# A change to a kernel

A Trainium2 kernel in raw Bass. Each change is traced through the code before it is run; then its result is given, and at the end why.

## The inputs

From the reference program:

~~~python
D_MODEL = 1024
BATCH = 1
SEQ = 128
DEPTH = 1
DEC_BATCH = 1
DEC_SEQ = 1024
PAST_LEN = 128
GRID_W = 64
H_A = 8
N_A = 64
D_A = H_A * N_A
H_B = 8
N_B = 64
D_B = H_B * N_B
LORA_W = 64
LORA_A = 64
LORA_G = 128
D_A_COLS = 3 * D_A + LORA_W + LORA_A + LORA_G
D_IN = D_A_COLS + 3 * D_B
WIN_R = 8
WIN_C = 16
N_EXPERTS = 16
EC_FACTOR = 2
D_EXPERT = 2816
RMS_EPS = 1e-6
GN_EPS = 64e-5
ATTN_SCALE = N_B ** -0.5
NEG_INF = -1e30
kernel_name = 'hybrid_rwkv7_natten_ec_diffusion_step'
_drawn_inputs = setup_inputs
def setup_inputs(seed: int = 0) -> dict:
    key = jax.random.key(seed)
    ks = jax.random.split(key, 40)
    nrm = lambda i, shape, s: jax.random.normal(ks[i], shape, jnp.float32) * s
    return {
        'x_prompt': nrm(0, (BATCH, SEQ, D_MODEL), 1.0),
        'x_sample': nrm(1, (DEC_BATCH, DEC_SEQ, D_MODEL), 1.0),
        'cache_na_k': nrm(2, (DEC_BATCH, DEPTH, PAST_LEN, H_B, N_B), 1.0),
        'cache_na_v': nrm(3, (DEC_BATCH, DEPTH, PAST_LEN, H_B, N_B), 1.0),
        'state_rwkv': nrm(4, (DEC_BATCH, DEPTH, 2, H_A, N_A, N_A), 0.5),
        'c': nrm(5, (DEC_BATCH, D_MODEL), 1.0),
        'c_ctx': nrm(6, (D_MODEL,), 1.0),
        'final_norm_g': 1.0 + nrm(7, (D_MODEL,), 0.05),
        'norm1_g': 1.0 + nrm(8, (DEPTH, D_MODEL), 0.05),
        'norm2_g': 1.0 + nrm(9, (DEPTH, D_MODEL), 0.05),
        'w_mod': nrm(10, (DEPTH, D_MODEL, 6 * D_MODEL), D_MODEL ** -0.5),
        'b_mod': nrm(11, (DEPTH, 6 * D_MODEL), 0.01),
        'w_in': nrm(12, (DEPTH, D_MODEL, D_IN), D_MODEL ** -0.5),
        'mu_prev': jax.random.uniform(ks[13], (DEPTH, D_A_COLS), jnp.float32, 0.0, 0.5),
        'mu_next': jax.random.uniform(ks[14], (DEPTH, D_A_COLS), jnp.float32, 0.0, 0.5),
        'w0': nrm(15, (DEPTH, 2, D_A), 0.5),
        'w_up': nrm(16, (DEPTH, 2, LORA_W, D_A), LORA_W ** -0.5),
        'a0': nrm(17, (DEPTH, 2, D_A), 0.5),
        'a_up': nrm(18, (DEPTH, 2, LORA_A, D_A), LORA_A ** -0.5),
        'g_up': nrm(19, (DEPTH, LORA_G, D_A), LORA_G ** -0.5),
        'k_k': 0.85 + nrm(20, (DEPTH, D_A), 0.05),
        'k_a': 1.0 + nrm(21, (DEPTH, D_A), 0.05),
        'r_k': nrm(22, (DEPTH, H_A, N_A), 0.1),
        'gn_g': 1.0 + nrm(23, (DEPTH, D_A), 0.05),
        'gn_b': nrm(24, (DEPTH, D_A), 0.01),
        'rpb': nrm(25, (DEPTH, H_B, 2 * WIN_R - 1, 2 * WIN_C - 1), 0.1),
        'w_out': nrm(26, (DEPTH, D_MODEL, D_MODEL), D_MODEL ** -0.5),
        'router': nrm(27, (DEPTH, D_MODEL, N_EXPERTS), D_MODEL ** -0.5),
        'e_gate': nrm(28, (DEPTH, N_EXPERTS, D_MODEL, D_EXPERT), D_MODEL ** -0.5),
        'e_up': nrm(29, (DEPTH, N_EXPERTS, D_MODEL, D_EXPERT), D_MODEL ** -0.5),
        'e_down': nrm(30, (DEPTH, N_EXPERTS, D_EXPERT, D_MODEL), D_EXPERT ** -0.5),
    }
def setup_inputs(seed=0):
    import zlib
    import numpy as np
    out = dict(_drawn_inputs(seed))
    spreads = {}
    factors = {'state_rwkv': 6.437, 'b_mod': 2.846, 'gn_g': 2.879, 'gn_b': 23.551, 'rpb': 3.77}
    for name, (base, spread) in spreads.items():
        noise = np.random.default_rng([zlib.crc32(name.encode()), seed]).standard_normal(out[name].shape)
        drawn = base * np.exp(spread * noise) if base else spread * noise
        out[name] = __import__('jax').numpy.asarray(drawn.astype(out[name].dtype))
    for name, factor in factors.items():
        out[name] = (out[name] * factor).astype(out[name].dtype)
    return out
~~~

## The kernel

This version passes the check below. Parts that the changes do not touch are left out, as marked.

~~~python
from contextlib import ExitStack
import concourse.bass as bass
from concourse import mybir
F32 = mybir.dt.float32
BF16 = mybir.dt.bfloat16
I32 = mybir.dt.int32
U32 = mybir.dt.uint32
ALU = mybir.AluOpType
ACT = mybir.ActivationFunctionType
AX = mybir.AxisListType
P = 128
D = 1024
KD = D // P
NS = 1024
NP = 128
NT = NS + NP
TILES = NT // P
HEADS = 8
HN = 64
DA = HEADS * HN
PAIRS = HEADS // 2
ACOLS = 3 * DA + 256
DIN = ACOLS + 3 * DA
GRID = 64
# ... lines 25 to 37 left out
PIECES = [(0, 512), (512, 512), (1024, 128)]
# ... lines 39 to 41 left out
class Chip:
# ... lines 43 to 45 left out
        self.bank = [ctx.enter_context(nc.psum_tensor(f"bank{i}", [P, 512], F32)) for i in range(8)]
    def sb(self, name, shape, dt=F32, ctx=None):
        return (ctx or self.ctx).enter_context(self.nc.sbuf_tensor(name, shape, dt))
    def sem(self, name):
        self.sems.append(self.nc.alloc_semaphore(name))
        return self.sems[-1]
    def hold(self, eng, sem, value):
        eng.wait_ge(sem, value)
        eng.sem_inc(self.passed, 1)
# ... lines 55 to 60 left out
    def __init__(self, eng, sem, chip=None):
        self.eng, self.sem, self.base, self.count, self.chip = eng, sem, 0, 0, chip
# ... lines 63 to 76 left out
    return bass.AP(tensor=ap.tensor, offset=row * P, ap=[[P, n], [1, P]])
def modulation(K, A):
    nc = K.nc
    CH = 512
    WB = 4
    NCH = 6 * D // CH
    ctx = ExitStack()
    with ctx:
# ... lines 85 to 87 left out
        sig = K.sb("cond_sig", [P, 16], ctx=ctx)
# ... lines 89 to 97 left out
        w_in = [K.sem(f"m_w_in{i}") for i in range(WB)]
# ... lines 99 to 109 left out
        with nc.Block() as block:
# ... lines 111 to 197 left out
            def _(act):
                act.wait_ge(vec_ok, 1)
                nc.scalar.activation(sig[:, :], K.vecT[:, V_C:V_C + 16], ACT.Sigmoid).then_inc(sig_ok, 1)
            @block.tensor
            def _(pe):
# ... lines 203 to 206 left out
                for c in range(NCH):
                    pe.wait_ge(w_in[c % WB], 16 * (c // WB + 1))
# ... lines 209 to 220 left out
def norm1(K, A):
    nc = K.nc
    ctx = ExitStack()
    with ctx:
# ... lines 225 to 229 left out
        sq_ok = K.sem("n1_sumsq")
# ... lines 231 to 237 left out
        with nc.Block() as block:
            @block.sync
            def _(sp):
                for i in range(TILES):
                    if i >= 3:
                        sp.wait_ge(xn_ok, i - 2)
                    src = A["x_sample"][0, i * P:(i + 1) * P, :] if i < 8 else A["x_prompt"][0, :, :]
                    sp.dma_start(xt[i % 3][:, :], src).then_inc(x_in[i % 3], 16)
            @block.scalar
            def _(act):
                def squares(i):
                    act.wait_ge(x_in[i % 3], 16 * (i // 3 + 1))
                    nc.scalar.activation(junk[:, :], xt[i % 3][:, :], ACT.Square,
                                         accum_out=ss[:, 0, i:i + 1]).then_inc(sq_ok, 1)
                    act.wait_ge(ms_ok, i + 1)
                    nc.scalar.activation(ss[:, 1, i:i + 1], ss[:, 2, i:i + 1], ACT.Sqrt).then_inc(rt_ok, 1)
                squares(0)
                for i in range(TILES):
# ... lines 256 to 259 left out
                    for k in range(4, 8):
                        last = nc.scalar.activation(K.hT[:, k, i * P:(i + 1) * P],
                                                    K.bank[4 + i % 4][:, (k - 4) * P:(k - 3) * P], ACT.Identity,
                                                    scale=K.s1[:, k, s:s + 1], bias=K.modT[:, SH1 * 8 + k, s:s + 1])
                    last.then_inc(a_ok, 1)
            @block.vector
            def _(dve):
                def normalise(i):
                    dve.wait_ge(sq_ok, i + 1)
                    nc.vector.tensor_scalar(ss[:, 2, i:i + 1], ss[:, 0, i:i + 1], 1.0 / D, EPS, ALU.mult,
                                            ALU.add).then_inc(ms_ok, 1)
                    dve.wait_ge(rt_ok, i + 1)
                    nc.vector.reciprocal(ss[:, 0, i:i + 1], ss[:, 1, i:i + 1]).then_inc(rc_ok, 1)
# ... lines 273 to 290 left out
            def _(pe):
                for i in range(TILES):
                    pe.wait_ge(xn_ok, i + 1)
                    if i >= 4:
                        pe.wait_ge(d_ok, i - 3)
                        pe.wait_ge(a_ok, i - 3)
                    for k in range(KD):
                        last = nc.tensor.transpose(K.bank[(0 if k < 4 else 4) + i % 4][:, (k % 4) * P:(k % 4 + 1) * P],
                                                   xn[i % 2][:, k * P:(k + 1) * P], K.ident[:, :])
                        if k % 4 == 3:
                            last.then_inc(t_ok, 1)
def rwkv(K, A):
    nc = K.nc
    ctx = ExitStack()
    PW = NT + 3
# ... lines 306 to 311 stand in the diff
            return K.sb("r_" + name, shape, dt, ctx=ctx)
        wblk = [sb(f"w{i}", [P, KD, P]) for i in range(2)]
        lora = sb("lora", [P, NT])
        sigg = sb("sigg", [P, NT])
        wup = [sb(f"wup{d}", [P, P]) for d in range(2)]
        gup = sb("gup", [P, P])
        pv = sb("pairvec", [P, 15])
        pc = sb("pairconst", [P, 4])
        lc = sb("loraconst", [P, 2])
        raw = sb("raw", [P, PW])
        r, k, v, kk, kds, t0, t1, sig, aa = (sb(n, [P, NT]) for n in
                                             ("r", "k", "v", "kk", "kds", "t0", "t1", "sig", "aa"))
        R, Q, B, KB = ([sb(f"{n}{d}", [P, NT]) for d in range(2)] for n in "RQBK")
# ... lines 325 to 335 left out
        S = [sb(f"S{d}", [P, P]) for d in range(2)]
        ST = [sb(f"ST{d}", [P, P]) for d in range(2)]
        bank = K.bank
        def sem(name):
            return K.sem("r_" + name)
        w_in = [sem(f"w_in{i}") for i in range(2)]
        up_in, st_in = sem("up_in"), sem("state_in")
        proj = sem("projected")
        rawd = sem("raw_copied")
# ... lines 345 to 357 stand in the diff
        mm, mm_ok, w0_ok = sem("M_psum"), sem("M_ok"), sem("W0_ok")
        xt, xt_ok, pps, p_ok = sem("XT_psum"), sem("XT_ok"), sem("PV_psum"), sem("PV_ok")
        ups, u_ok, ops, o_ok = sem("U_psum"), sem("U_ok"), sem("Y_psum"), sem("Y_ok")
# ... lines 361 to 367 stand in the diff
            return g if g == 8 or d == 0 else 7 - g
        with nc.Block() as block:
            @block.sync
            def _(sp):
# ... lines 372 to 382 stand in the diff
                        sp.dma_start(wup[d][HN:P, :], A["a_up"][0, d, :, bass.ds(p * P, P)]).then_inc(up_in, 16)
                    sp.dma_start(gup[:, :], A["g_up"][0, :, bass.ds(p * P, P)]).then_inc(up_in, 16)
                    for d in range(2):
                        for h in range(2):
# ... lines 387 to 392 stand in the diff
                            sp.dma_start(A["new_s"][0, 0, d, bass.ds(p * 2 + h, 1), :, :]
                                         .rearrange("a v k -> (a v) k"),
                                         ST[d][h * HN:(h + 1) * HN, h * HN:(h + 1) * HN]).then_inc(st_st, 16)
# ... lines 396 to 407 stand in the diff
                                                start=True, stop=True)
                    return last
# ... lines 410 to 445 stand in the diff
                            return p * (GR * per) + (g * per + i)
                        for d in range(2):
                            at = chunk_of(d, g) * P
                            for q, src in enumerate((Q[d], B[d], KB[d], v)):
# ... lines 450 to 452 left out
                        if g:
                            pe.wait_ge(o_ok, gv(2, 0))
# ... lines 455 to 537 left out
                            nc.tensor.matmul(bank[4 + d][:, 0:P], tok[d][:, 2, :], tok[d][:, 3, :],
                                             start=False, stop=True).then_inc(sps, 1)
                    pe.wait_ge(s_ok, p * NG + NG)
# ... lines 541 to 555 stand in the diff
                    for c, (at, m) in enumerate(PIECES):
                        dst = at + SAMPLE if at < NS else PROMPT
                        last = nc.scalar.activation(raw[:, dst:dst + m], bank[first + c][:, 0:m], ACT.Copy)
                    last.then_inc(rawd, 1)
                def full(out, first, func, **kw):
                    for c, (at, m) in enumerate(PIECES):
                        last = nc.scalar.activation(out[:, at:at + m], bank[first + c][:, 0:m], func, **kw)
# ... lines 563 to 568 stand in the diff
                act.wait_ge(shifted, 2)
                nc.scalar.activation(lora[0:HN, :], lora[0:HN, :], ACT.Tanh).then_inc(lora_ok, 1)
                act.wait_ge(proj, 2)
# ... lines 572 to 592 stand in the diff
                        nc.scalar.activation(B[d][:, :], t0[:, :], ACT.Exp, scale=DECAY)
# ... lines 594 to 599 stand in the diff
                        for d in range(2):
                            act.wait_ge(tr, gv(2, d + 1))
                            nc.scalar.activation(flat(tok[d][:, :, :]), bank[6 + d][:, :], ACT.Copy).then_inc(tr_ok, 1)
                        for lev in range(1, LV + 1):
                            for d in range(2):
                                act.wait_ge(tps, gv(2 * LV, 2 * (lev - 1) + d + 1))
                                dst = T[d] if lev == 1 else W[d]
                                nc.scalar.activation(flat(dst[:, :, :]), bank[4 + d][:, 0:2 * P],
                                                     ACT.Copy).then_inc(tt_ok, 1)
                        act.wait_ge(xt, gv(2, 2))
                        for d in range(2):
                            nc.scalar.activation(XT[d][:, :], bank[6][:, d * P:(d + 1) * P],
                                                 ACT.Copy).then_inc(xt_ok, 1)
                        for d in range(2):
                            act.wait_ge(ops, gv(2, d + 1))
# ... lines 615 to 626 stand in the diff
                V = nc.vector
                V.memset(raw[:, :], 0.0).then_inc(shifted, 1)
                V.memset(ST[0][:, :], 0.0)
                V.memset(ST[1][:, :], 0.0).then_inc(pair_ok, 1)
                link(V.tensor_tensor(lc[:, :], K.vecT[:, V_MUPL:V_MUPL + 2], K.vecT[:, V_MUNL:V_MUNL + 2], ALU.add))
                link(V.tensor_scalar(lc[:, :], lc[:, :], -1.0, 1.0, ALU.mult, ALU.add))
                def shift(out, c0, mp, mn):
                    for s, at, n in ((SAMPLE, 0, NS), (PROMPT, NS, NP)):
                        last = V.tensor_scalar(out[:, at:at + n], raw[:, s:s + n], c0, None, ALU.mult)
                    link(last)
                    for s, at, n in ((SAMPLE, 0, NS), (PROMPT, NS, NP)):
                        last = V.scalar_tensor_tensor(out[:, at:at + n], raw[:, s - 1:s - 1 + n], mp,
                                                      out[:, at:at + n], ALU.mult, ALU.add)
                    link(last)
                    for s, at, n in ((SAMPLE, 0, NS), (PROMPT, NS, NP)):
                        last = V.scalar_tensor_tensor(out[:, at:at + n], raw[:, s + 1:s + 1 + n], mn,
                                                      out[:, at:at + n], ALU.mult, ALU.add)
                    last.then_inc(shifted, 1)
                for i, out in enumerate((lora, sigg)):
                    dve.wait_ge(rawd, i + 1)
                    shift(out, lc[:, i:i + 1], K.vecT[:, V_MUPL + i:V_MUPL + i + 1],
# ... lines 648 to 650 left out
                with dve.Fori(0, PAIRS) as p:
                    link.enter(p, VL)
                    link(V.tensor_copy(pv[:, :], K.vecT[:, 0:60].rearrange("p (v q) -> p v q", q=PAIRS)
# ... lines 654 to 672 stand in the diff
                            link(V.tensor_tensor(t1[:, :], sig[:, :], t0[:, :], ALU.subtract))
                            link(V.tensor_tensor(wide(t1), wide(t1), tot(t0, P - 1).broadcast_to([P, TILES, P]), ALU.add))
                            cs, mi, to = t1, P // 2, 0
                        else:
                            cs, mi, to = t0, P // 2 - 1, P - 1
                        V.tensor_copy(mid[:, d, 0, :].unsqueeze(2), tot(cs, mi))
                        link(V.tensor_tensor(mid[:, d, 1, :].unsqueeze(2), tot(cs, to), tot(cs, mi), ALU.subtract))
                        if d == 0:
                            link(V.tensor_tensor(mid[:, d, 1, 0:7], mid[:, d, 1, 0:7], mid[:, d, 0, 1:8], ALU.add))
                        else:
                            link(V.tensor_tensor(mid[:, d, 1, 1:8], mid[:, d, 1, 1:8], mid[:, d, 0, 0:7], ALU.add))
# ... lines 684 to 702 stand in the diff
                        c = chunk_of(d, 0)
                        V.tensor_scalar(S[d][:, :], bank[6][:, d * P:(d + 1) * P], e1[:, d, c:c + 1], None,
                                        ALU.mult).then_inc(s_ok, 1)
                    for g in range(GR):
                        def gv(per, i, g=g):
                            return p * (GR * per) + (g * per + i)
# ... lines 709 to 713 left out
                        for d in range(2):
# ... lines 715 to 719 left out
                            V.tensor_tensor(W[d][:, :, :], W[d][:, :, :],
                                            K.ident[:, :].unsqueeze(1).broadcast_to([P, 2, P]), ALU.add).then_inc(w0_ok, 1)
# ... lines 722 to 739 left out
                        for d in range(2):
                            c = chunk_of(d, g)
                            dve.wait_ge(sps, gv(2, d + 1))
                            if g == GR - 2:
                                V.memset(S[d][:, :], 0.0).then_inc(s_ok, 1)
                                continue
                            V.tensor_scalar(S[d][:, :], S[d][:, :], e12[:, d, c:c + 1], None, ALU.mult)
# ... lines 747 to 773 stand in the diff
                    link.leave(PAIRS)
def attention(K, A):
# ... lines 776 to 789 left out
    with ctx:
        def sb(name, shape, dt=F32):
            return K.sb("t_" + name, shape, dt, ctx=ctx)
        def sem(name):
            return K.sem("t_" + name)
        wblk = [sb(f"w{i}", [P, KD, P]) for i in range(3)]
# ... lines 796 to 808 left out
        bank = K.bank
        w_in = [sem(f"w_in{i}") for i in range(3)]
        c_in = sem("cache_in")
        rp_in, sp_ok, tab_in, tab_ok, tab_base = sem("rpb_in"), sem("spread_ok"), sem("tab_in"), sem("tab_ok"), sem("prow_ok")
        proj, t_ps, t_ok = sem("proj"), sem("tok_psum"), sem("tok_ok")
# ... lines 814 to 818 left out
        o_ps, o_ok = sem("O_psum"), sem("O_ok")
        pair_ok = sem("pair_ok")
        w_in_v = A["w_in"].rearrange("l (k p) n -> p (l k) n", p=P)
# ... lines 822 to 827 left out
        with nc.Block() as block:
            @block.sync
            def _(sp):
# ... lines 831 to 837 left out
                with sp.Fori(0, PAIRS) as p:
                    sp.wait_ge(proj, p * 3 + 1)
                    for i in range(3):
                        sp.dma_start(wblk[i][:, :, :], w_in_v[:, :, bass.ds(p * P + (ACOLS + i * DA), P)])\
                          .then_inc(w_in[i], 16)
                    K.hold(sp, pair_ok, p + 1)
                    sp.dma_start(ckrow[:, :], A["cache_na_k"].rearrange("a b t h n -> (a b t) (h n)")
                                 [:, bass.ds(p * P, P)]).then_inc(c_in, 16)
                    sp.dma_start(cv[:, :], A["cache_na_v"].rearrange("a b t h n -> (a b t) (h n)")
                                 [:, bass.ds(p * P, P)]).then_inc(c_in, 16)
# ... lines 848 to 861 left out
            def _(pool):
                link = Link(pool, g_chain, K)
                pool.memset(prow[:, :], 0.0).then_inc(tab_base, 1)
                with pool.Fori(0, PAIRS) as p:
                    link.enter(p, 9)
                    K.hold(pool, tab_in, p * 64 + 64)
                    for half in range(2):
                        rows = slice(half * GRID, (half + 1) * GRID)
# ... lines 870 to 889 left out
            def _(pe):
                with pe.Fori(0, PAIRS) as p:
                    pe.wait_ge(pair_ok, p + 1)
                    for i in range(3):
# ... lines 894 to 896 left out
                        first = 0 if i != 1 else 3
# ... lines 898 to 970 left out
            def _(act):
                with act.Fori(0, PAIRS) as p:
# ... lines 973 to 992 left out
                    def normalised(i):
# ... lines 994 to 996 left out
                        nc.scalar.activation(pr[i % 3][:, 0:n], pr[i % 3][:, 0:n], ACT.Copy,
                                             scale=st[:, 2, i:i + 1]).then_inc(n_ok, 1)
# ... lines 999 to 1021 left out
            def _(dve):
# ... lines 1023 to 1027 left out
                with dve.Fori(0, PAIRS) as p:
# ... lines 1029 to 1069 left out
                    def reciprocal(i):
                        dve.wait_ge(e_ok, p * NU + (i + 1))
                        V.reciprocal(st[:, 2, i:i + 1], st[:, 1, i:i + 1]).then_inc(r_ok, 1)
# ... lines 1073 to 1088 left out
    return bass.AP(tensor=K.dram["mod_rows"].tensor, offset=(2 * KD * part + s) * P, ap=[[0, P], [2 * P, KD], [1, P]])
def output(K, A):
    nc = K.nc
    ctx = ExitStack()
    with ctx:
        def sb(name, shape, dt=F32):
            return K.sb("o_" + name, shape, dt, ctx=ctx)
        def sem(name):
            return K.sem("o_" + name)
# ... lines 1098 to 1107 left out
        bank = K.bank
        wo_in, row_in, x_in = [sem(f"wo_in{i}") for i in range(2)], sem("rows_in"), [sem(f"x_in{i}") for i in range(2)]
        v_chain, x2_ok, sq_ok, ms_ok, rt_ok, h2_ok = (sem(n) for n in ("dve_chain", "x2", "sumsq", "meansq", "root", "h2"))
        o_ps, h_ps, hta_ok, htv_ok, l_ps, max_ok, exp_ok, aff_ok, at_ps, at_ok = (
# ... lines 1112 to 1185 left out
            def _(act):
                for i in range(TILES):
                    act.wait_ge(x2_ok, i + 1)
                    nc.scalar.activation(junk[:, :], x2[:, i, :], ACT.Square, accum_out=st[:, 0, i:i + 1])\
                      .then_inc(sq_ok, 1)
                    act.wait_ge(ms_ok, i + 1)
                    nc.scalar.activation(st[:, 2, i:i + 1], st[:, 1, i:i + 1], ACT.Sqrt).then_inc(rt_ok, 1)
                    act.wait_ge(h_ps, i + 1)
                    nc.scalar.activation(h2T[:, 0:4, :].rearrange("p a b -> p (a b)"), bank[4][:, :], ACT.Copy)\
                      .then_inc(hta_ok, 1)
                    act.wait_ge(max_ok, i + 1)
                    nc.scalar.activation(aff[:, :], bank[6][:, 0:NE], ACT.Exp, bias=st[:, 3, i:i + 1],
                                         accum_out=st[:, 4, i:i + 1]).then_inc(exp_ok, 1)
                    act.wait_ge(at_ps, i + 1)
                    nc.scalar.activation(K.affT[:, i * P:(i + 1) * P], bank[7][0:NE, 0:P], ACT.Copy).then_inc(at_ok, 1)
# ... lines 1201 to 1267 left out
            def _(pe):
                pe.wait_ge(picked, 1)
                for j, src in enumerate((idxf, val)):
                    c = slice(j * NE, (j + 1) * NE)
                    nc.tensor.transpose(K.bank[0][:, c], src[:, 0:CAP], K.ident[0:NE, 0:NE])
                    last = nc.tensor.transpose(K.bank[1][0:CAPP, c], src[:, CAP:TOK], K.ident[0:NE, 0:NE])
                last.then_inc(turned, 1)
def experts(K, A):
    nc = K.nc
    ctx = ExitStack()
    DEPTH = 11
# ... lines 1279 to 1281 left out
    with ctx:
        def sb(name, shape, dt=F32):
            return K.sb("e_" + name, shape, dt, ctx=ctx)
        def sem(name):
            return K.sem("e_" + name)
# ... lines 1287 to 1299 left out
        bank = K.bank
        w_in = [sem(f"w_in{i}") for i in range(DEPTH)]
# ... lines 1302 to 1307 left out
        with nc.Block() as block:
            @block.sync
            def _(sp):
                gv = A["e_gate"].rearrange("l e (k p) f -> p (l e) k f", p=P)
                uv = A["e_up"].rearrange("l e (k p) f -> p (l e) k f", p=P)
                dv = A["e_down"].rearrange("l e (b p) n -> p (l e) b n", p=P)
                with sp.Fori(0, NE) as e:
                    for b in range(FB):
                        s = b % DEPTH
                        sp.wait_ge(used, e * FB + (b + 1))
                        sp.dma_start(wg[:, s, :, :], gv[:, bass.ds(e, 1), :, b * P:(b + 1) * P]
                                     .rearrange("p e k f -> p (e k) f")).then_inc(w_in[s], 16)
                        sp.dma_start(wu[:, s, :, :], uv[:, bass.ds(e, 1), :, b * P:(b + 1) * P]
                                     .rearrange("p e k f -> p (e k) f")).then_inc(w_in[s], 16)
                        sp.dma_start(wd[:, s, :], dv[:, bass.ds(e, 1), b, :].rearrange("p e n -> p (e n)"))\
                          .then_inc(w_in[s], 16)
# ... lines 1324 to 1423 left out
            def _(act):
# ... lines 1425 to 1437 left out
                def scaled(e):
                    act.wait_ge(free, e + 1)
                    act.wait_ge(i_ok, e + 2)
                    for j in range(2):
                        act.wait_ge(yp_ps, e * 2 + (j + 1))
                        nc.scalar.activation(yp[:, j * 512:(j + 1) * 512], bank[5][0:CAPP, :], ACT.Copy,
                                             scale=gcp[:, :]).then_inc(sa_ok, 1)
# ... lines 1445 to 1507 left out
def final(K, A):
    nc = K.nc
    ctx = ExitStack()
    with ctx:
        def sb(name, shape, dt=F32):
            return K.sb("f_" + name, shape, dt, ctx=ctx)
        def sem(name):
            return K.sem("f_" + name)
# ... lines 1516 to 1520 left out
        rows, f_in = sem("rows_in"), [sem(f"f_in{i}") for i in range(4)]
        chain, x_ok, sq_ok, ms_ok, rt_ok, y_ok = (sem(n) for n in ("chain", "x3", "sumsq", "meansq", "root", "y"))
# ... lines 1523 to 1525 left out
            def _(sp):
                for s in range(2):
                    sp.dma_start(gt2[:, s, :], mod_row(K, GT2, s)).then_inc(rows, 16)
                sp.dma_start(gf[:, :], bass.AP(tensor=A["final_norm_g"].tensor, offset=0, ap=[[0, P], [1, D]]))\
                  .then_inc(rows, 16)
                for i in range(TILES):
                    if i >= 4:
                        sp.wait_ge(y_st[i % 4], 16 * (i // 4))
                    src = K.dram["ffn"][i * P:(i + 1) * P, :] if i < 8 else K.dram["ffnp"][:, :]
                    sp.dma_start(f[i % 4][:, :], src).then_inc(f_in[i % 4], 16)
            @block.scalar
            def _(act):
                for i in range(TILES + 1):
                    if i < TILES:
                        act.wait_ge(x_ok, i + 1)
                        nc.scalar.activation(junk[:, :], K.x2[:, i, :], ACT.Square, accum_out=st[:, 0, i:i + 1])\
                          .then_inc(sq_ok, 1)
                        act.wait_ge(ms_ok, i + 1)
                        nc.scalar.activation(st[:, 2, i:i + 1], st[:, 1, i:i + 1], ACT.Sqrt).then_inc(rt_ok, 1)
                    if i:
                        t = i - 1
                        act.wait_ge(y_ok, t + 1)
                        dst = A["y_sample"][0, t * P:(t + 1) * P, :] if t < 8 else A["y_prompt"][0, :, :]
                        act.dma_start(dst, f[t % 4][:, :]).then_inc(y_st[t % 4], 16)
                for i in range(4):
                    act.wait_ge(y_st[i], 16 * len(range(i, TILES, 4)))
# ... lines 1552 to 1575 left out
        K = Chip(nc, ctx)
# ... lines 1577 to 1579 left out
        K.ident = K.sb("ident", [P, P])
        K.eps = K.sb("eps", [P, 3])
        K.zero = K.sb("zero", [P, D])
        K.vecT = K.sb("vecT", [P, V_ROWS])
        K.modT = K.sb("modT", [P, 16, 2])
        K.s1 = K.sb("s1", [P, KD, 2])
        K.affT = K.sb("affT", [NE, NT])
        K.idx = K.sb("idx", [P, NE + 1], U32)
        K.idxp = K.sb("idxp", [CAPP, NE + 1], U32)
        K.gate = K.sb("gate", [P, NE])
        K.gatep = K.sb("gatep", [CAPP, NE])
        big = K.sb("hT_x2", [P, KD * NT])
        K.hT = big[:, :].rearrange("p (k t) -> p k t", k=KD)
        K.x2 = big[:, :].rearrange("p (i n) -> p i n", i=TILES)
# ... lines 1594 to 1598 left out
                K.head_ones = K.sb("head_ones", [P, P], ctx=scan)
# ... lines 1600 to 1624 left out
def kernel(**inputs):
# ... lines 1626 to 1630 left out
    for name in _INS:
        a = np.ascontiguousarray(inputs[name])
        arrays["in_" + name] = a
        A[name] = nc.dram_tensor("in_" + name, a.shape, mybir.dt.from_np(a.dtype), kind="ExternalInput").ap()
    for name, shape in _OUTS:
        A[name] = nc.dram_tensor("out_" + name, shape, F32, kind="ExternalOutput").ap()
# ... lines 1637 to 1639 left out
~~~

## The check

Each version is built for the chip and then run in the instruction-level simulator with its race detector on. The run must end, and the outputs must be finite and agree with the reference within bounds. A version can fail by a data race, a semaphore race, a deadlock, NaN or inf, wrong values, a read of memory that it has not written, or a refusal by the build. The simulator fills memory that was never written with NaN and refuses most reads of bytes that still belong to an earlier tile. The race detector takes semaphore waits and drains, with what follows from them, as order. Queue order serves between TensorE's matmuls and transposes, except in the row-tile case below; on another engine it does not order a compute instruction's write after an earlier compute instruction's read, whatever the distance. It also counts as data races, when nothing orders them, two engines on one PSUM bank and 32-partition quadrant, reads included; two matmuls from different row tiles of one tiling mode into one bank and quadrant; and two Pool instructions in which different Q7 cores both read or both write the same 16 partitions, the cores being counted from each operand's start partition. A wait on an engine's compute instruction covers its earlier compute instructions. Most reads of SBUF or PSUM bytes last written under another tensor's name are refused, padding included.

## Change 1, to the kernel above

~~~diff
--- before.py
+++ after.py
@@ -306,6 +306,7 @@
     SAMPLE, PROMPT = 1, NS + 2
     LV = 6
     GR = TILES
+    ORDER = (1, 0, 2)
     BLK = 3 * PAIRS
     with ctx:
         def sb(name, shape, dt=F32):
@@ -345,13 +346,16 @@
         shifted = sem("shifted")
         lora_ok = sem("lora_ok")
         v_chain = sem("dve_chain")
-        sq_ok, norm_ps, norm_ok, norm_used = sem("ksq_ok"), sem("norm_psum"), sem("norm_ok"), sem("norm_used")
+        sq_ok, norm_ps, norm_ok, kk_ok = (sem(n) for n in ("ksq_ok", "norm_psum", "norm_ok", "kk_ok"))
+        bonus_ok, aa_used, aff_ok, kds_ok, rq_ok = (sem(n) for n in ("bonus_ok", "a_used", "kfactor_ok", "ksum_ok",
+                                                                     "RQ_ok"))
         gate_ps, gate_ok = sem("gate_psum"), sem("gate_ok")
         bonus_in, bonus_ps, y_sum = sem("bonus_in"), sem("bonus_psum"), sem("y_sum")
         mean_ps, centred, sqd = sem("mean_psum"), sem("centred"), sem("y_squared")
         var_ps, root_ok, prep_ok, pair_ok = sem("var_psum"), sem("root_ok"), sem("prep_ok"), sem("pair_ok")
+        pv_ok = sem("pairvec_ok")
         wg_ps, ag_ps, wg_ok, ag_ok = sem("wgate_psum"), sem("agate_psum"), sem("wgate_ok"), sem("agate_ok")
-        exps_in, exps_ok, gates_used = sem("exps_in"), sem("exps_ok"), sem("gates_used")
+        exps_in, exps_ok = sem("exps_in"), sem("exps_ok")
         st_t = sem("state_transposed")
         st_out, st_st = sem("state_out"), sem("state_stored")
         tr, tr_ok = sem("tokmajor_psum"), sem("tokmajor_ok")
@@ -361,7 +365,7 @@
         sps, s_ok = sem("S_psum"), sem("S_ok")
         tps, tt_ok = sem("T_psum"), sem("T_copied")
         xps, x_ok, yps, y_ok = sem("X_psum"), sem("X_ok"), sem("TX_psum"), sem("TX_ok")
-        VL = 76
+        VL = 66
         w_in_v = A["w_in"].rearrange("l (k p) n -> p (l k) n", p=P)
         NG = 2 * (GR + 1)
         def chunk_of(d, g):
@@ -372,11 +376,11 @@
                 for i in range(2):
                     c = (BLK + i) * P
                     sp.dma_start(wblk[i][:, :, :], w_in_v[:, :, c:c + P]).then_inc(w_in[i], 16)
+                sp.wait_ge(proj, 1)
+                sp.dma_start(wblk[0][:, :, :], w_in_v[:, :, DA:DA + P]).then_inc(w_in[0], 16)
                 with sp.Fori(0, PAIRS) as p:
-                    for i in range(3):
-                        sp.wait_ge(proj, p * 3 + (3 if i == 2 else 2))
-                        sp.dma_start(wblk[i % 2][:, :, :],
-                                     w_in_v[:, :, bass.ds(p * P + i * DA, P)]).then_inc(w_in[i % 2], 16)
+                    sp.wait_ge(proj, p * 3 + 2)
+                    sp.dma_start(wblk[1][:, :, :], w_in_v[:, :, bass.ds(p * P, P)]).then_inc(w_in[1], 16)
                     sp.wait_ge(pair_ok, p + 1)
                     for d in range(2):
                         sp.dma_start(wup[d][0:HN, :], A["w_up"][0, d, :, bass.ds(p * P, P)]).then_inc(up_in, 16)
@@ -387,6 +391,10 @@
                             sp.dma_start(ST[d][h * HN:(h + 1) * HN, h * HN:(h + 1) * HN],
                                          A["state_rwkv"][0, 0, d, bass.ds(p * 2 + h, 1), :, :]
                                          .rearrange("a v k -> (a v) k")).then_inc(st_in, 16)
+                    sp.wait_ge(proj, p * 3 + 3)
+                    sp.dma_start(wblk[0][:, :, :], w_in_v[:, :, bass.ds(p * P + 2 * DA, P)]).then_inc(w_in[0], 16)
+                    sp.wait_ge(proj, p * 3 + 5)
+                    sp.dma_start(wblk[0][:, :, :], w_in_v[:, :, bass.ds(p * P + (DA + P), P)]).then_inc(w_in[0], 16)
                     sp.wait_ge(st_out, p * 2 + 2)
                     for d in range(2):
                         for h in range(2):
@@ -396,12 +404,19 @@
                     K.hold(sp, st_st, p * 64 + 64)
             @block.tensor
             def _(pe):
-                def project(buf, first):
-                    for c, (at, n) in enumerate(PIECES):
-                        for kc in range(KD):
+                def project(buf, first, pieces=range(3), chunks=range(KD)):
+                    for c in pieces:
+                        at, n = PIECES[c]
+                        for kc in chunks:
                             last = nc.tensor.matmul(bank[first + c][:, 0:n], wblk[buf][:, kc, :],
                                                     K.hT[:, kc, at:at + n], start=(kc == 0), stop=(kc == KD - 1))
-                    last.then_inc(proj, 1)
+                    if 2 in pieces:
+                        last.then_inc(proj, 1)
+                def gates(d, rows):
+                    for b, col, (at, n) in ((6, 0, PIECES[0]), (7, 0, PIECES[1]), (5, 2 * P, PIECES[2])):
+                        last = nc.tensor.matmul(bank[b][:, col:col + n], wup[d][rows, :], lora[rows, at:at + n],
+                                                start=True, stop=True)
+                    return last
                 def full(lhsT, rhs, first):
                     for c, (at, n) in enumerate(PIECES):
                         last = nc.tensor.matmul(bank[first + c][:, 0:n], lhsT, rhs[:, at:at + n],
@@ -410,36 +425,43 @@
                 for i in range(2):
                     pe.wait_ge(w_in[i], 16)
                     project(i, 3 * i)
+                pe.wait_ge(w_in[0], 32)
+                pe.wait_ge(rawd, 2)
+                project(0, 3, pieces=[0])
+                pe.wait_ge(lora_ok, 2)
                 with pe.Fori(0, PAIRS) as p:
-                    pe.wait_ge(pair_ok, p + 1)
-                    pe.wait_ge(rawd, p * 3 + 2)
-                    pe.wait_ge(w_in[0], p * 32 + 32)
-                    project(0, 0)
+                    pe.wait_ge(up_in, p * 80 + 80)
+                    pe.wait_ge(root_ok, p + 1)
+                    gates(0, slice(0, HN)).then_inc(wg_ps, 1)
+                    project(0, 3, pieces=[1])
+                    pe.wait_ge(wg_ok, p * 2 + 1)
+                    project(0, 3, pieces=[2])
                     pe.wait_ge(w_in[1], p * 16 + 32)
-                    project(1, 3)
+                    project(1, 0, pieces=[0])
                     pe.wait_ge(rawd, p * 3 + 3)
+                    gates(0, slice(HN, P)).then_inc(ag_ps, 1)
+                    project(1, 0, pieces=[1, 2])
+                    pe.wait_ge(sq_ok, p + 1)
+                    pe.wait_ge(ag_ok, p * 2 + 1)
+                    full(K.head_ones[:, :], t0, 3).then_inc(norm_ps, 1)
+                    pe.wait_ge(norm_ok, p + 1)
+                    gates(1, slice(0, HN)).then_inc(wg_ps, 1)
+                    pe.wait_ge(rawd, p * 3 + 4)
                     pe.wait_ge(w_in[0], p * 32 + 48)
-                    project(0, 0)
-                    pe.wait_ge(rawd, p * 3 + 4)
-                    pe.wait_ge(sq_ok, p + 1)
-                    full(K.head_ones[:, :], t0, 3).then_inc(norm_ps, 1)
-                    pe.wait_ge(lora_ok, 2)
-                    pe.wait_ge(up_in, p * 80 + 80)
-                    pe.wait_ge(rawd, p * 3 + 5)
-                    for d in range(2):
-                        if d:
-                            pe.wait_ge(wg_ok, p * 2 + 1)
-                        full(wup[d][0:HN, :], lora[0:HN, :], 0).then_inc(wg_ps, 1)
-                        if d:
-                            pe.wait_ge(ag_ok, p * 2 + 1)
-                        else:
-                            pe.wait_ge(norm_ok, p + 1)
-                        full(wup[d][HN:P, :], lora[HN:P, :], 3).then_inc(ag_ps, 1)
+                    project(0, 0, pieces=[0])
+                    pe.wait_ge(wg_ok, p * 2 + 2)
+                    gates(1, slice(HN, P)).then_inc(ag_ps, 1)
+                    project(0, 0, pieces=[1, 2])
+                    pe.wait_ge(ag_ok, p * 2 + 2)
+                    full(gup[:, :], sigg, 3).then_inc(gate_ps, 1)
                     pe.wait_ge(st_in, p * 64 + 64)
                     for d in range(2):
                         last = nc.tensor.transpose(bank[6][:, d * P:(d + 1) * P], ST[d][:, :], K.ident[:, :])
                     last.then_inc(st_t, 1)
                     pe.wait_ge(prep_ok, p + 1)
+                    pe.wait_ge(rq_ok, p * 2 + 2)
+                    pe.wait_ge(rawd, p * 3 + 5)
+                    pe.wait_ge(gate_ok, p + 1)
                     pe.wait_ge(s_ok, p * NG + 2)
                     for g in range(GR):
                         def gv(per, i, g=g):
@@ -541,15 +563,17 @@
                     for d in range(2):
                         last = nc.tensor.transpose(bank[6][:, d * P:(d + 1) * P], S[d][:, :], K.ident[:, :])
                     last.then_inc(st_t, 1)
+                    pe.wait_ge(bonus_in, p + 1)
                     pe.wait_ge(o_ok, p * (2 * GR) + 2 * GR)
-                    full(gup[:, :], sigg, 0).then_inc(gate_ps, 1)
-                    pe.wait_ge(bonus_in, p + 1)
                     full(K.head_ones[:, :], aa, 3).then_inc(bonus_ps, 1)
                     pe.wait_ge(y_sum, p + 1)
-                    pe.wait_ge(gate_ok, p + 1)
                     full(K.head_ones[:, :], t0, 0).then_inc(mean_ps, 1)
+                    pe.wait_ge(bonus_ok, p + 1)
+                    pe.wait_ge(w_in[0], p * 32 + 64)
+                    project(0, 3, pieces=[0], chunks=range(0, 4))
                     pe.wait_ge(sqd, p + 1)
-                    full(K.head_ones[:, :], t1, 3).then_inc(var_ps, 1)
+                    full(K.head_ones[:, :], t1, 0).then_inc(var_ps, 1)
+                    project(0, 3, pieces=[0], chunks=range(4, KD))
             @block.scalar
             def _(act):
                 def copy_raw(first):
@@ -563,6 +587,7 @@
                     return last
                 def flat(ap):
                     return ap.rearrange("p a b -> p (a b)")
+                act.sem_inc(root_ok, 1)
                 act.wait_ge(shifted, 1)
                 act.wait_ge(proj, 1)
                 copy_raw(0)
@@ -572,21 +597,16 @@
                 copy_raw(3)
                 act.wait_ge(shifted, 3)
                 nc.scalar.activation(sigg[:, :], sigg[:, :], ACT.Sigmoid).then_inc(lora_ok, 1)
+                def gates(out, **kw):
+                    for b, col, (at, n) in ((6, 0, PIECES[0]), (7, 0, PIECES[1]), (5, 2 * P, PIECES[2])):
+                        last = nc.scalar.activation(out[:, at:at + n], bank[b][:, col:col + n], ACT.Sigmoid, **kw)
+                    return last
                 with act.Fori(0, PAIRS) as p:
-                    for i in range(3):
+                    def block_raw(i):
                         act.wait_ge(proj, p * 3 + (3 + i))
                         act.wait_ge(shifted, p * 3 + (3 + i))
-                        copy_raw(3 if i == 1 else 0)
-                    act.wait_ge(norm_ps, p + 1)
-                    full(sig, 3, ACT.Sqrt, bias=K.eps[:, 1:2]).then_inc(norm_ok, 1)
-                    act.wait_ge(norm_used, p + 1)
-                    for d in range(2):
-                        if d:
-                            act.wait_ge(gates_used, p * 2 + 1)
-                        act.wait_ge(wg_ps, p * 2 + (d + 1))
-                        full(sig, 0, ACT.Sigmoid, bias=pv[:, 6 + d:7 + d]).then_inc(wg_ok, 1)
-                        act.wait_ge(ag_ps, p * 2 + (d + 1))
-                        full(aa, 3, ACT.Sigmoid, bias=pv[:, 8 + d:9 + d]).then_inc(ag_ok, 1)
+                        copy_raw(0 if i else 3)
+                    def decays(d):
                         act.wait_ge(exps_in, p * 2 + (d + 1))
                         nc.scalar.activation(R[d][:, :], t0[:, :], ACT.Exp, scale=-DECAY)
                         nc.scalar.activation(Q[d][:, :], t1[:, :], ACT.Exp, scale=-DECAY)
@@ -594,6 +614,33 @@
                         nc.scalar.activation(e1[:, d, :], mid[:, d, 0, :], ACT.Exp, scale=-DECAY)
                         nc.scalar.activation(e12[:, d, :], mid[:, d, 1, :], ACT.Exp,
                                              scale=-DECAY).then_inc(exps_ok, 1)
+                    act.wait_ge(pair_ok, p + 1)
+                    act.wait_ge(pv_ok, p + 1)
+                    act.wait_ge(wg_ps, p * 2 + 1)
+                    gates(sig, bias=pv[:, 6:7]).then_inc(wg_ok, 1)
+                    block_raw(0)
+                    act.wait_ge(ag_ps, p * 2 + 1)
+                    gates(aa, bias=pv[:, 8:9]).then_inc(ag_ok, 1)
+                    decays(0)
+                    act.wait_ge(ag_ok, p * 2 + 1)
+                    nc.scalar.activation(kds[:, :], aa[:, :], ACT.Identity, scale=pv[:, 11:12],
+                                         bias=pc[:, 3:4]).then_inc(aff_ok, 1)
+                    block_raw(1)
+                    act.wait_ge(norm_ps, p + 1)
+                    full(t1, 3, ACT.Sqrt, bias=K.eps[:, 1:2]).then_inc(norm_ok, 1)
+                    act.wait_ge(wg_ps, p * 2 + 2)
+                    gates(sig, bias=pv[:, 7:8]).then_inc(wg_ok, 1)
+                    act.wait_ge(aa_used, p * 2 + 1)
+                    act.wait_ge(ag_ps, p * 2 + 2)
+                    act.wait_ge(aff_ok, p * 2 + 1)
+                    gates(aa, bias=pv[:, 9:10]).then_inc(ag_ok, 1)
+                    decays(1)
+                    block_raw(2)
+                    act.wait_ge(aa_used, p * 2 + 2)
+                    nc.scalar.activation(aa[:, :], aa[:, :], ACT.Identity, scale=pv[:, 11:12],
+                                         bias=pc[:, 3:4]).then_inc(aff_ok, 1)
+                    act.wait_ge(gate_ps, p + 1)
+                    full(sig, 3, ACT.Copy).then_inc(gate_ok, 1)
                     for g in range(GR):
                         def gv(per, i, g=g):
                             return p * (GR * per) + (g * per + i)
@@ -615,12 +662,21 @@
                             at = chunk_of(d, g) * P
                             nc.scalar.activation((t0, t1)[d][:, at:at + P], bank[2 + d][:, 0:P],
                                                  ACT.Copy).then_inc(o_ok, 1)
-                    act.wait_ge(gate_ps, p + 1)
-                    full(sig, 0, ACT.Copy).then_inc(gate_ok, 1)
                     act.wait_ge(centred, p + 1)
                     nc.scalar.activation(t1[:, :], t0[:, :], ACT.Square).then_inc(sqd, 1)
                     act.wait_ge(var_ps, p + 1)
-                    full(kk, 3, ACT.Sqrt, bias=K.eps[:, 2:3], scale=1.0 / HN).then_inc(root_ok, 1)
+                    full(t1, 0, ACT.Sqrt, bias=K.eps[:, 2:3], scale=1.0 / HN).then_inc(root_ok, 1)
+            @block.gpsimd
+            def _(pool):
+                with pool.Fori(0, PAIRS) as p:
+                    for d in range(2):
+                        K.hold(pool, exps_ok, p * 2 + (d + 1))
+                        K.hold(pool, shifted, p * 3 + 5)
+                        K.hold(pool, kk_ok, p + 1)
+                        nc.gpsimd.tensor_tensor(Q[d][:, :], Q[d][:, :], kk[:, :], ALU.mult)
+                        nc.gpsimd.tensor_tensor(R[d][:, :], R[d][:, :], r[:, :], ALU.mult).then_inc(rq_ok, 1)
+                    K.hold(pool, aff_ok, p * 2 + 2)
+                    nc.gpsimd.tensor_tensor(kds[:, :], kds[:, :], aa[:, :], ALU.add).then_inc(kds_ok, 1)
             @block.vector
             def _(dve):
                 link = Link(dve, v_chain)
@@ -654,19 +710,13 @@
                                        [:, :, bass.ds(p, 1)].rearrange("p v q -> p (v q)")))
                     link(V.tensor_tensor(pc[:, 0:3], pv[:, 0:3], pv[:, 3:6], ALU.add))
                     link(V.tensor_scalar(pc[:, 0:3], pc[:, 0:3], -1.0, 1.0, ALU.mult, ALU.add))
-                    link(V.tensor_scalar(pc[:, 3:4], pv[:, 11:12], -1.0, 1.0, ALU.mult, ALU.add))
-                    for i, out in enumerate((r, k, v)):
+                    V.tensor_scalar(pc[:, 3:4], pv[:, 11:12], -1.0, 1.0, ALU.mult, ALU.add).then_inc(pv_ok, 1)
+                    def block(i, out):
+                        j = ORDER[i]
                         dve.wait_ge(rawd, p * 3 + (3 + i))
-                        shift(out, pc[:, i:i + 1], pv[:, i:i + 1], pv[:, 3 + i:4 + i])
+                        shift(out, pc[:, j:j + 1], pv[:, j:j + 1], pv[:, 3 + j:4 + j])
                         dve.wait_ge(shifted, p * 3 + (4 + i))
-                        if i == 1:
-                            link(V.tensor_scalar(kk[:, :], k[:, :], pv[:, 10:11], None, ALU.mult))
-                            V.tensor_tensor(t0[:, :], kk[:, :], kk[:, :], ALU.mult).then_inc(sq_ok, 1)
-                    dve.wait_ge(norm_ok, p + 1)
-                    V.reciprocal(t1[:, :], sig[:, :]).then_inc(norm_used, 1)
-                    dve.wait_ge(norm_used, p + 1)
-                    link(V.tensor_tensor(kk[:, :], kk[:, :], t1[:, :], ALU.mult))
-                    for d in range(2):
+                    def cumulated(d):
                         dve.wait_ge(wg_ok, p * 2 + (d + 1))
                         link(V.tensor_tensor_scan(t0[:, :], K.scan_keep[:, :], sig[:, :], 0.0, ALU.mult, ALU.add))
                         if d:
@@ -684,19 +734,33 @@
                         link(V.tensor_tensor(wide(t0), wide(cs), mid[:, d, 0, :].unsqueeze(2).broadcast_to([P, TILES, P]),
                                              ALU.subtract))
                         V.tensor_tensor(t1[:, :], t0[:, :], sig[:, :], ALU.subtract).then_inc(exps_in, 1)
+                    def products(d):
                         dve.wait_ge(exps_ok, p * 2 + (d + 1))
+                        dve.wait_ge(ag_ok, p * 2 + (d + 1))
                         link(V.tensor_tensor(KB[d][:, :], B[d][:, :], k[:, :], ALU.mult))
-                        link(V.tensor_tensor(B[d][:, :], B[d][:, :], kk[:, :], ALU.mult))
-                        link(V.tensor_tensor(B[d][:, :], B[d][:, :], aa[:, :], ALU.mult))
-                        link(V.tensor_tensor(R[d][:, :], R[d][:, :], r[:, :], ALU.mult))
-                        link(V.tensor_tensor(Q[d][:, :], Q[d][:, :], kk[:, :], ALU.mult))
-                        link(V.tensor_scalar(aa[:, :], aa[:, :], pv[:, 11:12], pc[:, 3:4], ALU.mult, ALU.add))
-                        link(V.tensor_tensor(KB[d][:, :], KB[d][:, :], aa[:, :], ALU.mult))
-                        if d == 0:
-                            V.tensor_copy(kds[:, :], aa[:, :]).then_inc(gates_used, 1)
-                        else:
-                            V.tensor_tensor(kds[:, :], kds[:, :], aa[:, :], ALU.add).then_inc(gates_used, 1)
-                        dve.wait_ge(gates_used, p * 2 + (d + 1))
+                        V.tensor_tensor(B[d][:, :], B[d][:, :], aa[:, :], ALU.mult).then_inc(aa_used, 1)
+                        dve.wait_ge(aa_used, p * 2 + (d + 1))
+                    dve.wait_ge(pair_ok, p + 1)
+                    cumulated(0)
+                    block(0, k)
+                    link(V.tensor_scalar(kk[:, :], k[:, :], pv[:, 10:11], None, ALU.mult))
+                    dve.wait_ge(exps_ok, p * 2 + 1)
+                    V.tensor_tensor(t0[:, :], kk[:, :], kk[:, :], ALU.mult).then_inc(sq_ok, 1)
+                    products(0)
+                    dve.wait_ge(aff_ok, p * 2 + 1)
+                    link(V.tensor_tensor(KB[0][:, :], KB[0][:, :], kds[:, :], ALU.mult))
+                    dve.wait_ge(norm_ok, p + 1)
+                    link(V.reciprocal(t1[:, :], t1[:, :]))
+                    V.tensor_tensor(kk[:, :], kk[:, :], t1[:, :], ALU.mult).then_inc(kk_ok, 1)
+                    dve.wait_ge(kk_ok, p + 1)
+                    block(1, r)
+                    link(V.tensor_tensor(B[0][:, :], B[0][:, :], kk[:, :], ALU.mult))
+                    cumulated(1)
+                    block(2, v)
+                    products(1)
+                    link(V.tensor_tensor(B[1][:, :], B[1][:, :], kk[:, :], ALU.mult))
+                    dve.wait_ge(aff_ok, p * 2 + 2)
+                    link(V.tensor_tensor(KB[1][:, :], KB[1][:, :], aa[:, :], ALU.mult))
                     V.memset(pc[:, 0:1], 0.0).then_inc(prep_ok, 1)
                     dve.wait_ge(st_t, p * 2 + 1)
                     for d in range(2):
@@ -747,27 +811,32 @@
                             link(V.scalar_tensor_tensor(ST[d][:, :], bank[4 + d][:, 0:P], e12[:, d, c:c + 1],
                                                         K.head_mask[:, :], ALU.mult, ALU.mult))
                             V.tensor_tensor(S[d][:, :], S[d][:, :], ST[d][:, :], ALU.add).then_inc(s_ok, 1)
+                        if g == 0:
+                            dve.wait_ge(kds_ok, p + 1)
+                            link(V.tensor_tensor(kds[:, :], kds[:, :], k[:, :], ALU.mult))
+                        elif g == 1:
+                            V.scalar_tensor_tensor(aa[:, :], r[:, :], pv[:, 12:13], kds[:, :], ALU.mult,
+                                                   ALU.mult).then_inc(bonus_in, 1)
                     dve.wait_ge(st_t, p * 2 + 2)
                     for d in range(2):
                         V.tensor_copy(ST[d][:, :], bank[6][:, d * P:(d + 1) * P]).then_inc(st_out, 1)
-                    link(V.tensor_tensor(kds[:, :], kds[:, :], k[:, :], ALU.mult))
-                    V.scalar_tensor_tensor(aa[:, :], r[:, :], pv[:, 12:13], kds[:, :], ALU.mult,
-                                           ALU.mult).then_inc(bonus_in, 1)
+                    dve.wait_ge(o_ok, p * (2 * GR) + 2 * GR)
+                    V.tensor_tensor(t0[:, :], t0[:, :], t1[:, :], ALU.add).then_inc(y_sum, 1)
                     dve.wait_ge(bonus_ps, p + 1)
                     for c, (at, n) in enumerate(PIECES):
                         last = V.tensor_tensor(kds[:, at:at + n], v[:, at:at + n], bank[3 + c][:, 0:n], ALU.mult)
-                    link(last)
-                    dve.wait_ge(o_ok, p * (2 * GR) + 2 * GR)
-                    V.tensor_tensor(t0[:, :], t0[:, :], t1[:, :], ALU.add).then_inc(y_sum, 1)
+                    last.then_inc(bonus_ok, 1)
+                    dve.wait_ge(y_sum, p + 1)
                     dve.wait_ge(mean_ps, p + 1)
                     for c, (at, n) in enumerate(PIECES):
                         last = V.scalar_tensor_tensor(t0[:, at:at + n], bank[c][:, 0:n], -1.0 / HN, t0[:, at:at + n],
                                                       ALU.mult, ALU.add)
                     last.then_inc(centred, 1)
-                    dve.wait_ge(root_ok, p + 1)
-                    link(V.reciprocal(t1[:, :], kk[:, :]))
+                    dve.wait_ge(root_ok, p + 2)
+                    link(V.reciprocal(t1[:, :], t1[:, :]))
                     link(V.tensor_tensor(t0[:, :], t0[:, :], t1[:, :], ALU.mult))
                     link(V.tensor_scalar(t0[:, :], t0[:, :], pv[:, 13:14], pv[:, 14:15], ALU.mult, ALU.add))
+                    dve.wait_ge(bonus_ok, p + 1)
                     link(V.tensor_tensor(t0[:, :], t0[:, :], kds[:, :], ALU.add))
                     V.tensor_tensor(K.yA[:, bass.ds(p, 1), :].rearrange("p a t -> p (a t)"), t0[:, :], sig[:, :],
                                     ALU.mult).then_inc(pair_ok, 1)
~~~

### Trace

1. Hunks in order.
 - ORDER `(1, 0, 2)`: blocks now run k, r, v.
 - Semaphores: `norm_used` and `gates_used` go; `kk_ok, bonus_ok, aa_used, aff_ok, kds_ok, rq_ok, pv_ok` come. VL goes from 76 to 66.
 - SP: wblk[0] preloads k; per pair it loads r into wblk[1], v into wblk[0], then the next k into wblk[0].
 - PE: `project` in pieces; `gates` uses banks 6, 7 and 5[256:384].
 - PE tail: bonus in 3-5, mean in 0-2, next k piece 0 in bank 3, variance in 0-2.
 - ACT: `root_ok` gets an initial increment; gates, decays and affine steps are interleaved.
 - Pool: new Q, R and kds products.
 - DVE: reordered, with bonus work inside the g loop.

2. Weight loads. w_in[0] is 16 (lora), 32 (k of pair 0), 48 (v), 64 (next k). PE waits `p*32+48`, `p*32+64`, and 32 before the loop; these agree for p=0 and p=1 (80, 96). w_in[1] is 16, then 32 at p=0, matching `p * 16 + 32`. proj is 2 after lora, then k=3, r=4, v=5 at p=0. SP waits `p*3+2` before r: at p=1 that is 5, when r's reads (proj 4) have ended. v into wblk[0] waits proj 3, after k. The next k waits proj 5, after v. On the last pair the offset is 3·128 + 640 = 1024, the first v column, inside the tensor; that load is legal and only wasted.

3. SP order against deadlock. At p=0 SP waits `proj 2`, `pair_ok 1`, issues up_in and st_in, then waits proj 3. PE needs up_in 80 and root_ok 1, the latter given by `act.sem_inc(root_ok, 1)`. up_in counts 2·2·16+16 = 80. At p=1 pair_ok 2 is the last DVE increment of pair 0. SP first passes `st_out` and its `hold` on the store, both fed without needing pair 1. No cycle appears.

4. PE head at p=0. `project(0,3,pieces=[0])` writes bank 3 after `rawd 2`. `gates(0, ...)` writes banks 6, 7, 5[256:384]; bank 5 was read by copy_raw(3), covered by rawd 2. `project` piece 1 writes bank 4, piece 2 writes bank 5[0:128] after `wg_ok p*2+1`. Its start=True clears bank 5's bits, but the gate groups there are single and finished. Then r piece 0 goes to bank 0. After `rawd p*3+3` the a-gates write banks 6, 7, 5. ACT copied k from 3-5 (rawd 3) after reading the w-gates in its own order. r pieces 1 and 2 go to banks 1 and 2. Could ACT's read of bank 5 in the a-gates meet a PE write of 5? PE waits `ag_ok` before `full(...,3)`. Ordered.

5. Norm: `full(head_ones, t0, 3)` after sq_ok. ACT's Sqrt into t1 increments norm_ok. PE then writes gates(1) w into 6, 7, 5; the Sqrt read of 5 is closed by norm_ok. rawd 4 (r copied) precedes v into bank 0. wg_ok 2 precedes the a-gates. v pieces 1, 2 go to banks 1, 2. `ag_ok 2` precedes the gate in banks 3-5. The S transposes into bank 6 follow ag_ok 2 too. ACT order: w(0), block_raw(0), gates aa, decays(0), aff, block_raw(1), norm, w(1), a(1), decays(1), block_raw(2), aff 2, gate copy. Each producer is considered next.

6. DVE and ACT interleaving. cumulated(0) waits wg_ok 1 and writes t0, t1, increments exps_in. ACT block_raw(0) needs `shifted p*3+3`: 1 from the memset, 2 from lora, 3 from sigg. Good. DVE block 0 waits rawd 3, writes k through shift, shifted 4. raw WAR for r: ACT waits shifted 4. decays(0) waits exps_in 1 and writes R, Q, B and e's. DVE then waits exps_ok 1 before t0 = kk²; t0's reader is ACT's R exponential, closed. products(0) waits exps_ok and ag_ok. ACT norm writes t1; its earlier reader is ACT's own Q exponential and its writer DVE. A same-engine write after read must be ordered: ACT waits norm_ps, which PE gave after sq_ok, which DVE gave after exps_ok 1. Closed.

7. sig: gates(1) overwrites sig after DVE cumulated(0) read it. ACT passed exps_in 1 in decays(0), and that increment is on the last reader. Closed. aa: overwritten after `aa_used 1` (B product) and `aff_ok 1` (kds affine). kds at p=1: the ACT write follows pair_ok 2. kds is read by DVE's KB[0] after aff_ok 1, and Pool writes kds after aff_ok 2. Does that order Pool behind the DVE read of kds? The ACT aff 2 waits aa_used 2, which follows DVE's KB[0] link and later waits. Closed.

8. cumulated(1): t0 was read by PE's norm; DVE passed norm_ok. t1 was read by kk's product, covered by kk_ok. Its writes of mid and e1 for d=1 are on separate slices. sig is read after wg_ok 2. `block(1, r)` before it needs rawd 4, which ACT gives in block_raw(1), needing proj 4: PE's r projection needs only `ag_ok 1`'s precursors. Then `decays(1)` waits exps_in 2, given by cumulated(1). ACT before that needs aa_used 1 and ag_ps 2; PE's ag_ps 2 waits rawd 4, wg_ok 2 and w_in 48. All met earlier.

9. block_raw(2) needs `shifted 5` (r shifted) and proj 5. block(2,v) needs rawd 5. ACT aff 2 waits `aa_used 2` from products(1), which waits exps_ok 2 and ag_ok 2. aff 2 writes aa in place; the Pool kds add then reads aa, and DVE's KB[1] reads aa after aff_ok 2.

10. Gate copy: `full(sig, 3, ACT.Copy)` overwrites sig. DVE's last sig read is the exps_in 2 subtract, and ACT waited on it. ACT's bias reads of pv wait pv_ok; pc[:,3] is on the same increment.

11. pc: `V.memset(pc[:, 0:1], 0.0)` on prep_ok overwrites pc read by shift; the link after the first shift step orders it.

12. Pool reads Q[d], kk, r. At d=0: exps_ok 1, shifted 5 (r written), kk_ok 1. kk at the next pair is rewritten by DVE after pair_ok; Q's Pool read is covered by rq_ok, which PE waits. Does the R increment cover Q? A wait on an engine's compute instruction covers its earlier compute instructions. Operands: all SBUF F32, two-input multiply, legal on Pool. Each core stays in its own partitions. At pair 1 ACT writes R, Q after PE's uses through pair_ok. r: DVE block(1) of pair 1 after Pool's read, through PE's rq_ok and on to pair_ok. kk: the same chain.

13. `hold`: `eng.sem_inc(self.passed, 1)` is a shared counter already used by SP and Pool elsewhere; whether its total is checked is not printed.

14. Main loop: ACT's outputs write t0 and t1 per chunk. Before: t0 last read by ACT decays(1) on ACT, and ACT is past tr, which follows prep_ok. DVE waited exps_ok 2 before prep_ok. Closed.

15. bonus inside g: g==0 waits `kds_ok`, multiplies kds by k with a link. g==1 writes aa and increments bonus_in. Is aa's earlier reader Pool? kds_ok closes it; DVE's KB[1] read is linked. The kds read by g==1 is linked. PE's bonus matmul now waits bonus_in before o_ok. The `continue` at `g == GR - 2` (7) does not skip g 0 or 1.

16. Banks at the loop: `rawd p*3+5`, `gate_ok` precede use of 0-5. After it, transposes into bank 6, then bonus into 3-5 after o_ok. Bank 3 was read by ACT outputs (bank 2+d). Banks 4 and 5: DVE reads of state for the prompt chunk close by `s_ok p*NG+NG`. Mean into 0-2: y_sum follows all outputs; reads of banks 0, 1 in the loop lie partly in lines left out, but precede outputs.

17. Tail: bonus_ok precedes next-k chunks 0-3 in bank 3; variance goes to banks 0-2 after sqd (DVE's centred precedes). Chunks 4-7 continue bank 3 with start=False; no other start in bank 3 intervenes. var_ps then Sqrt `full(t1, 0, ...)`: t1 was read by PE's variance, closed. root_ok is 1+1 at p=0, and DVE waits `p + 2`. At the next pair PE waits root_ok p+1 = 2, so r into bank 0 follows the Sqrt read.

18. At pair 1, gates(0) writes banks 6 and 7. Bank 6 was read by DVE for st_out: PE waits y_sum, later on the DVE queue than st_out; a wait on that later increment covers it. Bank 5 was read by DVE's bonus product; bonus_ok. wup[d] reload: SP waits pair_ok. Does that cover PE's reads? Yes, through ag_ok.

19. sig at pair 1: ACT waits `pair_ok p+1` before gates. K.hT: is it free while the last k projection, pair 4's piece 0, is unfinished at block end? It drains on queue; the block end is a barrier, and the result is never read. SP's last load is waited by PE's `w_in[0] p*32+64`.

20. link count. Per pair VL=66. Per pair: head: 1 copy, 2 on pc = 3. shift: 2 links × 3 = 6. cumulated: scan 1; d=1 adds 2; mid 1; add 1; wide 1; so 4 + 6 = 10. products: 1 each = 2. Others before the loop: kk, KB0, reciprocal, B0, B1, KB1 = 6. Sum 27. g loop: state links of 8 chunks × 2 directions × 1 = 16 give 43, plus line 746, which is the unlinked scale; kds 1 gives 44. Tail: reciprocal, mult, scalar, add = 4, giving 48. Lines 722 to 739 and 709 to 719 hold the rest: 18 = 9 × 2, one link per direction per chunk.

21. Against the old 76: head 4; shift 6; kk 1; kk mult 1; cumulated 10; products 7 × 2 = 14 (KB, B, B, R, Q, aa, KB); loop 16; tail kds 1, last 1, reciprocal, mult, scalar, add 4. Sum 58, plus the same 18 = 76. The new constant 66 agrees.

22. The `V.tensor_scalar` of S scale is unlinked before `ST`, whose link covers it. In the head, `V.tensor_copy(mid...)` precedes a link. Fine. Is `e1` at the S[d] initial read ready? exps_ok 2 passed.

23. DVE's t0 add at y_sum: t0, t1 from o_ok; then `dve.wait_ge(y_sum, p+1)`. ACT's Square writes t1 after centred; DVE's t1 read is before. PE reads t0 for mean, closed by mean_ps. kds at bonus: rewritten after bonus_ps while the g==1 read is on DVE; bonus_ps follows bonus_in. Closed.

24. st_t into bank 6 at the start of a pair: the same bank's a-gate read is closed by ag_ok 2. lora_ok 2 before the loop covers both lora halves; SP's gup reload is after pair_ok, following gate_ps. ACT reads pv at d=1 while DVE rewrites pv only in the next pair: before `pair_ok` DVE has passed gate-dependent waits, so it is closed.

25. Weighing. Every counted wait matches and no unordered pair was found; the riskiest new access is bank 3 holding the half-summed next k while variance runs, closed by `pe.wait_ge(bonus_ok, p + 1)` and the move of variance to banks 0-2. Left-out loop lines are the residual risk. The forecast is a pass.

Verdict before the run: it passes the check (chance of passing: 73 in 100).

### Result

The version passed the check.

## Why change 1 passed

A near version failed with a data race:

~~~text
PsumBankConflict: PSUM bank conflict (core 0): PE WRITE(bank3) and the earlier Activation READ(bank3) both use PSUM bank 3, partitions 0-31, and nothing orders them: the earlier instruction is Activation instruction #264 and engine PE is only synchronized with Activation instructions through #262.
Prior Instruction I-3653 : ACT Activation wait:S[r_Y_psum]>=R[Activation_tmp_3595] out=[dt.float32@r_t1_set+1024:[[1152, 128], [1, 128]]] in=[dt.float32@bank3_set:[[512, 128], [1, 128]], 0, 1, 0] func=ActivationFunctionType.Copy  update:S[r_Y_ok]++1
[cut]
~~~

From that version to this one:

~~~diff
--- before.py
+++ after.py
@@ -565,6 +565,6 @@
                     last.then_inc(st_t, 1)
                     pe.wait_ge(bonus_in, p + 1)
+                    pe.wait_ge(o_ok, p * (2 * GR) + 2 * GR)
                     full(K.head_ones[:, :], aa, 3).then_inc(bonus_ps, 1)
-                    pe.wait_ge(o_ok, p * (2 * GR) + 2 * GR)
                     pe.wait_ge(y_sum, p + 1)
                     full(K.head_ones[:, :], t0, 0).then_inc(mean_ps, 1)
~~~

The easiest place to break was the bonus product `full(K.head_ones[:, :], aa, 3)`, which writes banks 3 to 5. Before the change, `pe.wait_ge(o_ok, p * (2 * GR) + 2 * GR)` stood ahead of it, before the gate product. `bonus_in` also came from DVE at the tail of the pair. The change moves `bonus_in` to `g == 1`, so it no longer says anything about the last chunk.

ACT reads `bank[2 + d][:, 0:P]` into `(t0, t1)[d]` and increments `o_ok`. With `GR` 9, the full 18 per pair covers the read of bank 3 at g = 8, d = 1. In this version that wait precedes the bonus product.

The near version had it one line later. Its message names a PE write of bank 3 against an Activation read of `bank3` into `r_t1` at 1024, which is 8 · 128, the g = 8 chunk. The read is instruction #264, and PE was synchronized only through #262. The PE instruction is not printed, but the bonus product is the only instruction that the moved wait passes, and it writes bank 3.

The deciding rule is in the check and the message: two engines on one bank and quadrant, reads included, must be ordered. The Trainium skill's PSUM page states the same hazard for the chip.

The trace in hindsight. The forecast was right. Step 16 decided it: "bonus into 3-5 after o_ok" and "Bank 3 was read by ACT outputs". Step 25 put the riskiest access elsewhere, on the next k in bank 3; `bonus_ok` does close that one, but the near run failed at the bonus product.

Step 1 is false in "Q, R and kds products": the Pool's kds operation is `ALU.add`. Step 8 is false in counting e1 among the writes of cumulated(1): ACT's `decays` writes e1. Step 6 names only the R exponential as t0's reader, though the B exponential reads t0 too; `exps_ok` covers both.

The link recount holds: 48 printed plus 18 gives 66, and 58 plus 18 gives 76. Where the 18 sit lies in left-out lines, but the difference of 10 is printed.

Step 16 on banks 0 and 1 rested on left-out lines, step 13 on an unprinted total, and step 19's "the block end is a barrier" on a guess; the pass shows no fault from them in the simulator.

To carry over. When a producer's increment is moved earlier in a loop, check whether the waiter relied on its old late position for a PSUM bank's last readers, and find the explicit wait that now covers the final iteration's read.
